# A change to a kernel

A Trainium2 kernel in Tile. Each change is traced through the code before it is run; then its result is given, and at the end why.

## The inputs

From the reference program:

~~~python
D_MODEL = 2048
BATCH = 1
SEQ = 256
DEPTH = 1
DEC_BATCH = 8
DEC_SEQ = 8
PAST_LEN = 1024
PAGE_SIZE = 128
D_CONV = D_MODEL // 2
CONV_WIDTH = 3
HEAD_DIM = 64
N_HEADS = (D_MODEL // 2) // HEAD_DIM
N_KV_HEADS = N_HEADS // 4
GROUP = N_HEADS // N_KV_HEADS
D_ATTN = N_HEADS * HEAD_DIM
D_KV = N_KV_HEADS * HEAD_DIM
WINDOW = 128
NUM_BUCKETS = 32
MAX_DISTANCE = 128
D_FF = -(-8 * D_MODEL // (3 * 256)) * 256
EPS = 1e-6
SPLIT_SIZES = (D_CONV, D_CONV, D_CONV, D_ATTN, D_KV, D_KV, D_MODEL, D_MODEL)
D_IN_PROJ = 3 * D_CONV + D_ATTN + 2 * D_KV + 2 * D_MODEL
kernel_name = 'hybrid_shortconv_swa_sink_decoder_step'
_drawn_inputs = setup_inputs
def setup_inputs(seed: int = 0) -> dict:
    key = jax.random.key(seed)
    ks = jax.random.split(key, 20)
    f32 = jnp.float32
    wc = min(WINDOW, PAST_LEN)
    def nrm(k, shape, scale):
        return jax.random.normal(k, shape, f32) * scale
    return {
        'x_prompt': nrm(ks[0], (BATCH, SEQ, D_MODEL), 1.0),
        'x_sample': nrm(ks[1], (DEC_BATCH, DEC_SEQ, D_MODEL), 1.0),
        'cache_k': nrm(ks[2], (DEPTH, DEC_BATCH, wc, N_KV_HEADS, HEAD_DIM), 1.0),
        'cache_v': nrm(ks[3], (DEPTH, DEC_BATCH, wc, N_KV_HEADS, HEAD_DIM), 1.0),
        'state_conv': nrm(ks[4], (DEPTH, DEC_BATCH, CONV_WIDTH - 1, D_CONV), 1.0),
        'rel_bias': nrm(ks[5], (NUM_BUCKETS, N_HEADS), 0.5),
        'w_in': nrm(ks[6], (DEPTH, D_MODEL, D_IN_PROJ), D_MODEL ** -0.5),
        'w_conv': nrm(ks[7], (DEPTH, CONV_WIDTH, D_CONV), CONV_WIDTH ** -0.5),
        'w_conv_out': nrm(ks[8], (DEPTH, D_CONV, D_MODEL), D_CONV ** -0.5),
        'sinks': nrm(ks[9], (DEPTH, N_HEADS), 0.5),
        'w_attn_out': nrm(ks[10], (DEPTH, D_ATTN, D_MODEL), D_ATTN ** -0.5),
        'w_o': nrm(ks[11], (DEPTH, D_MODEL, D_MODEL), D_MODEL ** -0.5),
        'g_mix': 1.0 + nrm(ks[12], (DEPTH, D_MODEL), 0.02),
        'g_ffn': 1.0 + nrm(ks[13], (DEPTH, D_MODEL), 0.02),
        'w_gate': nrm(ks[14], (DEPTH, D_MODEL, D_FF), D_MODEL ** -0.5),
        'w_up': nrm(ks[15], (DEPTH, D_MODEL, D_FF), D_MODEL ** -0.5),
        'w_down': nrm(ks[16], (DEPTH, D_FF, D_MODEL), D_FF ** -0.5),
        'g_final': 1.0 + nrm(ks[17], (D_MODEL,), 0.02),
    }
def setup_inputs(seed=0):
    import zlib
    import numpy as np
    out = dict(_drawn_inputs(seed))
    spreads = {}
    factors = {'sinks': 8.0, 'g_ffn': 4.149, 'g_final': 2.825}
    for name, (base, spread) in spreads.items():
        noise = np.random.default_rng([zlib.crc32(name.encode()), seed]).standard_normal(out[name].shape)
        drawn = base * np.exp(spread * noise) if base else spread * noise
        out[name] = __import__('jax').numpy.asarray(drawn.astype(out[name].dtype))
    for name, factor in factors.items():
        out[name] = (out[name] * factor).astype(out[name].dtype)
    return out
~~~

## The kernel

This version passes the check below. Parts that the changes do not touch are left out, as marked.

~~~python
import math
from contextlib import ExitStack
import concourse.bass as bass
import concourse.tile as tile
from concourse import mybir
from concourse._compat import with_exitstack
F32 = mybir.dt.float32
F32R = mybir.dt.float32r
AF = mybir.ActivationFunctionType
ALU = mybir.AluOpType
AX = mybir.AxisListType
PSUM = bass.MemoryType.PSUM
D = 2048
TP, NB, TS = 256, 8, 8
T = TP + NB * TS
DC = 1024
NH, NKV, HD, GRP = 16, 4, 64, 4
DKV = NKV * HD
WIN = 128
NBK = 32
FF = 5632
EPS = 1e-6
NEG = -1.0e30
P = 128
KC = D // P
CW = 256
KT = 4
O_B, O_C, O_H, O_Q = 0, DC, 2 * DC, 3 * DC
O_K = O_Q + NH * HD
O_V = O_K + DKV
O_GC = O_V + DKV
O_GA = O_GC + D
EL = 384
TOK = [(0, 128), (128, 128), (256, 64)]
PIECES = (16, 16, 12)
KP = 2
SW = 512
SUMS = ("T1", "T3", "T2", "T4")
@with_exitstack
def hybrid_layer(ctx: ExitStack, tc: tile.TileContext, a: dict, o: list):
# ... lines 41 to 43 left out
    cst = ctx.enter_context(tc.tile_pool(name="cst", bufs=1))
    early = ExitStack()
    wp = ctx.enter_context(tc.tile_pool(name="wp", bufs=3, side="right"))
    wk = [early.enter_context(tc.tile_pool(name="wk", bufs=2, side="right"))]
    more = []
    turn = {"wraw": 0, "whi": 0, "wlo": 0}
    ring = {"wraw": 4, "whi": 3, "wlo": 3}
    acc = ctx.enter_context(tc.tile_pool(name="acc", bufs=4, space=PSUM))
    aux = ctx.enter_context(tc.tile_pool(name="aux", bufs=4, space=PSUM))
    dr = ctx.enter_context(tc.tile_pool(name="dr", bufs=1, space=bass.MemoryType.DRAM))
    def ps_acc(name):
        return acc.tile([P, 512], F32, tag="acc", name=name)
    def ps_aux(name):
        return aux.tile([P, 512], F32, tag="aux", name=name)
    uid = [0]
    def u(s):
        uid[0] += 1
        return f"{s}_{uid[0]}"
    def after(*marks):
        es = ExitStack()
        for m in marks:
            es.enter_context(tc.issue_after(m.ins))
        return es
    UL = TP + 2 + NB * (TS + 2)
    def tmp(tag, name):
        return wk[0].tile([P, UL], F32, tag=tag, name=u(name))
    def ring_tile(tag, shape, dt):
        extra = {"wraw": 2, "whi": 1, "wlo": 1}[tag]
        i = turn[tag]
        turn[tag] = (i + 1) % (ring[tag] + (extra if more else 0))
        if i >= ring[tag]:
            return more[0].tile(shape, dt, tag=tag, name=u(tag), bufs=extra)
        return wp.tile(shape, dt, tag=tag, name=u(tag), bufs=ring[tag])
    def load_block(src, shape, behind=()):
        raw = ring_tile("wraw", shape, F32)
        n = src.shape[-1] // shape[-1]
        nc.sync.dma_start(raw[:, :n, :], src.rearrange("p (k n) -> p k n", k=n))
        hi, lo = ring_tile("whi", shape, F32R), ring_tile("wlo", shape, F32R)
        last["low"] = lo
        with after(*behind):
            split_to(hi[:, :n, :], lo[:, :n, :], raw[:, :n, :])
        return hi, lo
    def split_to(hi, lo, src):
        last["hi"] = nc.scalar.activation(hi, src, AF.Copy)
        last["lo"] = nc.vector.tensor_sub(lo, src, hi.bitcast(F32))
# ... lines 89 to 91 left out
    def tick():
        if side_work[0] is not None:
            with after(*(last[k] for k in ("hi", "lo", "mm") if k in last)):
                next(side_work[0], None)
    def product(wt, xh, xl, name):
        ps = [ps_acc(u(name)) for _ in range(2)]
        k0, nk, n = 0, wt.shape[0] * KT, KT
        for b in range(wt.shape[0]):
# ... lines 100 to 103 left out
            for k, c in order:
                kc = k0 + k
                for i, (w, x) in enumerate(((hi, xh), (hi, xl), (lo, xh))):
                    last["mm"] = nc.tensor.matmul(
                        ps[c][:, :T], w[:, k, c * P:(c + 1) * P], x(kc),
                        start=(kc == 0 and i == 0), stop=(kc == nk - 1 and i == 2),
                    )
            k0 += n
            while pending:
                with after(last["lo"]):
                    pending.pop(0)()
            tick()
        return ps
    def flip(ap):
        *rest, (step, n) = ap.ap
        return bass.AP(ap.tensor, ap.offset + (n - 1) * step, [*rest, (-step, n)])
    NP_ = FF // P // (2 * KP)
    w_s = {
        (n, g, i): dr.tile([P, KP * SW], F32, name=f"{n}_{g}_{i}")
        for n in SUMS for g in range(2) for i in range(NP_)
    }
    marks = cst.tile([1, 200], F32, name="marks")
    pace = cst.tile([1, 1], F32, name="pace")
    paced = [0]
    def at_pace():
        i = paced[0]
        paced[0] += 1
        nc.vector.tensor_copy(marks[:, i:i + 1], last["low"][0:1, 0, 0:1].bitcast(F32))
        return nc.gpsimd.tensor_copy(pace, marks[:, i:i + 1])
    def flat(ap):
        return ap.rearrange("p n -> (p n)").rearrange("(a b) -> a b", b=2048)
    def block(n, g, i):
        return w_s[n, g, i] if n in SUMS else w_d[n][g, i]
    def sum_steps():
        units = []
        k0 = 0
        for nf in PIECES:
            n = nf // (2 * KP)
            units += [(g, i) for g in range(2) for i in range(k0, k0 + n)]
            k0 += n
        stages = []
        for dst, first, second in (
            ("T1", "B11", "B12"), ("T3", "B22", "B12"), ("T2", "T1", "B22"), ("T4", "T2", "B21"),
        ):
            stages += [(dst, first, False), (dst, second, True)]
        for s in range(len(units) + len(stages) - 1):
            for x in reversed(range(len(stages))):
                if 0 <= s - x < len(units):
                    g, i = units[s - x]
                    yield stages[x], g, i
    sums = sum_steps()
    def sum_step():
        step = next(sums, None)
        if step is None:
            return
        (dst, src, add), g, i = step
        p = at_pace()
        with after(p):
            if add:
                nc.gpsimd.dma_start(flat(block(dst, g, i)), flat(block(src, g, i)), accum_op=ALU.add, max_dma_last_dim=8192)
            else:
                nc.gpsimd.dma_start(flat(block(dst, g, i)), flat(block(src, g, i)))
    ident = cst.tile([P, P], F32, name="ident")
    nc.gpsimd.memset(ident, 0.0)
# ... lines 168 to 171 left out
    busy = cst.tile([P, P], mybir.dt.bfloat16, name="busy")
    nc.vector.memset(busy, 1.0)
    ones = cst.tile([P, P], F32, name="ones")
    nc.vector.memset(ones, 1.0)
    st_sb = cst.tile([P, 8, 2 * NB], F32, name="st_sb")
    sink_bc = cst.tile([P, NH], F32, name="sink_bc")
    nsink = cst.tile([P, NH], F32, name="nsink")
    sink_s = cst.tile([P, 1], F32, name="sink_s")
    bias_s = cst.tile([P, WIN + TS], F32, name="bias_s")
    blk = cst.tile([64, NB], F32, name="blk")
    rb = cst.tile([P, T], F32, name="rb")
    rbsq = cst.tile([P, T], F32, name="rbsq")
    rbq = cst.tile([P, T], F32, name="rbq")
    def root_steps(v, s, r, out):
        nc.scalar.activation(r, v, AF.Abs_reciprocal_sqrt)
        nc.vector.scalar_tensor_tensor(s, r, -0.5, r, op0=ALU.mult, op1=ALU.mult)
        nc.vector.tensor_mul(s, s, v)
        nc.vector.scalar_tensor_tensor(out, s, 1.5, r, op0=ALU.add, op1=ALU.mult)
    xp = ctx.enter_context(tc.tile_pool(name="xp", bufs=1))
    xh_t = xp.tile([P, KC, T], F32R, tag="xh", name="xh_t")
    xl_t = xp.tile([P, KC, T], F32R, tag="xl", name="xl_t")
    first = xp.tile([P, 56 + KC * T], F32, tag="hT", name="first")
# ... lines 194 to 198 left out
    e_scr = dr.tile([NH, EL], F32, name="e_scr")
    def xh(kc):
        return xh_t[:, kc, :]
    def xl(kc):
        return xl_t[:, kc, :]
    def in_pair(i, name):
        return product(a["w_in"][i], xh, xl, name)
    zp = ExitStack()
    zz = zp.enter_context(tc.tile_pool(name="zz", bufs=1, side="right"))
    qs = zz.tile([P, 2, NB, GRP * TS], F32, name="qs")
    kT = zz.tile([P, 2, T], F32, name="kT")
    vT = zz.tile([P, 2, T], F32, name="vT")
    vn = [zz.tile([P, DKV], F32, name=f"vn{t}") for t in range(3)]
    pr_p = ExitStack()
    pr = pr_p.enter_context(tc.tile_pool(name="pr", bufs=1, side="right"))
    sp = ExitStack()
    st = sp.enter_context(tc.tile_pool(name="st", bufs=1))
    def x_load(c0, n, eng):
        eng.dma_start(hT[:, c0:c0 + n, :], a["x"][:, 56 + c0 * T:56 + (c0 + n) * T].rearrange("p (k t) -> p k t", k=n))
    nc.scalar.dma_start(first[:, 0:56 + T], a["x"][:, 0:56 + T])
    x_load(1, 1, nc.scalar)
    nc.scalar.activation(ones[0:1, 0:1], ones[0:1, 0:1], AF.Copy)
    wm = ps_aux("wm")
    for _ in range(9):
        nc.tensor.matmul(
            wm.rearrange("p (r n) -> p r n", r=4), busy, busy.unsqueeze(1).to_broadcast([P, 4, P]), start=True, stop=True
        )
    mark = {}
    def x_prep(kc):
        m1 = nc.scalar.activation(xh_t[:, kc, :], hT[:, kc, :], AF.Copy, scale=g_mix[:, kc:kc + 1])
        m2 = nc.vector.scalar_tensor_tensor(
            xl_t[:, kc, :], hT[:, kc, :], g_mix[:, kc:kc + 1], xh_t[:, kc, :].bitcast(F32),
            op0=ALU.mult, op1=ALU.subtract,
        )
        mark[kc] = (m1, m2)
    def square_step(k):
        sq = rbsq if k == 0 else tmp("tc", "sq")[:, :T]
        nc.scalar.activation(sq, hT[:, k, :], AF.Square)
        if k:
            nc.vector.tensor_add(rbsq, rbsq, sq)
    def norm_root(v, out):
        pb = ps_aux(u("pb"))
        nc.tensor.matmul(pb[:, :T], ones, rbsq, start=True, stop=True)
        nc.vector.tensor_scalar(v, pb[:, :T], 1.0 / D, EPS, op0=ALU.mult, op1=ALU.add)
        root_steps(v, rbsq, out, out)
    CK = 2 * DKV
    XA = {0: ((2, 1),), 1: ((3, 1),), 2: ((4, 2),), 3: ((6, 2),), 4: ((8, 2),), 5: ((10, 2),), 6: ((12, 4),)}
    def kv_product(tiles):
        ps = [ps_acc(u("kv")) for _ in range(4)]
        k0 = 0
        for i, n in enumerate(tiles):
# ... lines 250 to 252 left out
            raw = st.tile([P, 1, CK], F32, name=u("raw1")) if n == 1 else ring_tile("wraw", [P, 2, CK], F32)
            for h in range(1 if i else 2):
                hs_ = slice(h * DKV, h * DKV + DKV) if i == 0 else slice(0, CK)
                nc.sync.dma_start(raw[:, :n, hs_], a["w_kv"][:, k0:k0 + n, hs_])
            for c0, cn in XA.get(i, ()):
                x_load(c0, cn, nc.sync)
            hi, lo = ring_tile("whi", [P, 2, CK], F32R), ring_tile("wlo", [P, 2, CK], F32R)
            last["low"] = lo
            if i:
                with after(*mark[k0 + n - 1]):
                    split_to(hi[:, :n, :], lo[:, :n, :], raw[:, :n, :])
            else:
                halves = [slice(h * DKV, h * DKV + DKV) for h in range(2)]
                for h_ in halves:
                    cast = nc.vector.tensor_copy(hi[:, :n, h_], raw[:, :n, h_])
# ... lines 268 to 278 left out
            for k, c, m in steps:
                kc = k0 + k
                w, x = ((hi, xh), (hi, xl), (lo, xh))[m]
                last["mm"] = nc.tensor.matmul(
                    ps[c][:, :T], w[:, k, c * P:(c + 1) * P], x(kc),
                    start=(kc == 0 and m == 0), stop=(kc == KC - 1 and m == 2),
                )
            k0 += n
            tick()
        return ps
    rel = st.tile([NBK, NH], F32, name="rel")
    oh = st.tile([NBK, WIN], F32, name="oh")
    sk = a["sinks"]
    def start_rest():
        for _ in range(3):
# ... lines 294 to 301 left out
        with after(at_pace()):
            nc.gpsimd.dma_start(sink_bc, a["sinks_u"].partition_broadcast(P))
            nc.gpsimd.dma_start(sink_s, bass.AP(sk.tensor, sk.offset, [[1, NH], [0, TS], [1, 1]]))
            nc.gpsimd.dma_start(st_sb, a["state_conv"])
            nc.gpsimd.dma_start(blk, a["c_block"])
        square_step(next(todo))
        yield
        pe_ = ps_aux("pe_")
        nc.tensor.matmul(pe_[:NH, :WIN], rel, oh, start=True, stop=True)
        e_sb = st.tile([NH, EL], F32, name="e_sb")
        nc.vector.memset(e_sb, NEG)
# ... lines 313 to 322 left out
        nc.gpsimd.dma_start(
            bias_s, bass.AP(e_scr.tensor, e_scr.offset + WIN - TS, [[EL, NH], [1, TS], [1, WIN + TS]])
        )
        yield
# ... lines 327 to 329 left out
    def kv_out(c):
        dst = (kT if c < 2 else vT)[:, c % 2, :]
        if c % 2:
            nc.scalar.activation(dst, ps_kv[c][:, :T], AF.Copy)
        else:
            nc.vector.tensor_copy(dst, ps_kv[c][:, :T])
    for c in range(4):
# ... lines 337 to 339 left out
    yy = yp.enter_context(tc.tile_pool(name="yy", bufs=1))
    cv_h = yy.tile([P, 8, T], F32R, name="cv_h")
    cv_l = yy.tile([P, 8, T], F32R, name="cv_l")
    at_h = yy.tile([P, 8, T], F32R, name="at_h")
    at_l = yy.tile([P, 8, T], F32R, name="at_l")
    g18 = yy.tile([P, 8, 2 + 2 * NB], F32, name="g18")
    q_sb = pr.tile([P, 8, TP], F32, name="q_sb")
    def kv_natural(t):
        t0, tn = TOK[t]
        pk = ps_aux(u("pk"))
        for j in range(2):
            nc.tensor.transpose(pk[:tn, j * P:(j + 1) * P], vT[:, j, t0:t0 + tn], ident)
        nc.scalar.activation(vn[t][:tn, :], pk[:tn, 0:DKV], AF.Copy)
        if t == 1:
            nc.gpsimd.dma_start(nv_p[0, 0].rearrange("t h d -> t (h d)"), vn[1])
        elif t == 2:
            nc.gpsimd.dma_start(nv_s[0, :, WIN - TS:WIN].rearrange("b t h d -> b t (h d)"), vn[2][:tn, :])
    def cache_steps():
        for dst, s in ((nk_s, a["cache_k"]), (nv_s, a["cache_v"])):
            for b in range(0, NB, 4):
                yield (
                    dst[0, b:b + 4, 0:WIN - TS].rearrange("b t h d -> b (t h d)"),
                    s[0, b:b + 4, TS:WIN].rearrange("b t h d -> b (t h d)"),
                )
    PARTS = ((0, 0, WIN), (1, WIN, 3 * WIN))
    def bias_load(j, gp):
        bias = pr.tile([P, 4 * 2 * WIN], F32, tag="bias", name=u("bias"), bufs=2)
        bias = bias.rearrange("p (a g k) -> p a g k", a=2, g=2)
        for par in range(2):
            h0 = (2 * j + par) * GRP + gp * 2
            nc.gpsimd.dma_start(
                bias[:, par],
                bass.AP(e_scr.tensor, e_scr.offset + h0 * EL, [[1, P], [EL, 2], [1, 2 * WIN]]),
            )
        return bias
    def prompt_scores(j, gp, bias):
        s = pr.tile([P, 4, 3 * WIN], F32, tag="s", name=u("s"), bufs=1)
        ps0 = [ps_aux(u("ps0")) for _ in range(2)]
        ps1 = [ps_aux(u("ps1")) for _ in range(2)]
        for gi in range(2):
            for par in range(2):
                rows = slice(par * 64, par * 64 + 64)
                nc.tensor.matmul(
                    ps1[par][:, gi * 256:(gi + 1) * 256], q_sb[rows, j * 4 + gp * 2 + gi, WIN:2 * WIN],
                    kT[rows, j, 0:2 * WIN], start=True, stop=True,
                )
        for gi in range(2):
            for par in range(2):
                rows = slice(par * 64, par * 64 + 64)
                nc.tensor.matmul(
                    ps0[par][:, gi * WIN:(gi + 1) * WIN], q_sb[rows, j * 4 + gp * 2 + gi, 0:WIN],
                    kT[rows, j, 0:WIN], start=True, stop=True,
                )
        for par in range(2):
            nc.vector.tensor_add(
                s[:, par * 2:par * 2 + 2, WIN:3 * WIN], ps1[par].rearrange("p (g k) -> p g k", g=2),
                flip(bias[:, par]),
            )
            nc.vector.tensor_add(
                s[:, par * 2:par * 2 + 2, 0:WIN], ps0[par][:, 0:2 * WIN].rearrange("p (g k) -> p g k", g=2),
                flip(bias[:, par, :, 0:WIN]),
            )
        return s
    def prompt_softmax(j, gp, s):
        mx = wk[0].tile([P, 2, 4], F32, tag="mx", name=u("mx"))
        den = wk[0].tile([P, 2, 4], F32, tag="den", name=u("den"))
        es = wk[0].tile([P, 2, 4], F32, tag="es", name=u("es"))
        un = j * 2 + gp
        def heads(t):
            return t[:, un * 4:un * 4 + 4].unsqueeze(1).to_broadcast([P, 2, 4])
        for i, k0, k1 in PARTS:
            nc.vector.tensor_reduce(mx[:, i, :], s[:, :, k0:k1], axis=AX.X, op=ALU.max)
        nc.vector.scalar_tensor_tensor(
            mx, mx, -1.0, heads(nsink), op0=ALU.mult, op1=ALU.min,
        )
        nc.vector.tensor_add(es, heads(sink_bc), mx)
        for i, k0, k1 in PARTS:
            for n in range(4):
                nc.scalar.activation(
                    s[:, n, k0:k1], s[:, n, k0:k1], AF.Exp, bias=mx[:, i, n:n + 1],
                    accum_out=den[:, i, n:n + 1],
                )
        nc.scalar.activation(es, es, AF.Exp)
        return den, es
    def prompt_norm(s, den, es):
        nc.vector.tensor_add(den, den, es)
        nc.vector.reciprocal(den, den)
        for i, k0, k1 in PARTS:
            if i == 0:
                nc.vector.tensor_tensor(
                    s[:, :, k0:k1], s[:, :, k0:k1],
                    den[:, i, :].unsqueeze(2).to_broadcast([P, 4, k1 - k0]), op=ALU.mult,
                )
            else:
                for n in range(4):
                    nc.scalar.activation(s[:, n, k0:k1], s[:, n, k0:k1], AF.Copy, scale=den[:, i, n:n + 1])
    def turn_store(dst, src):
        for rb in range(4):
            nc.gpsimd.dma_start(
                dst[:, rb, :].rearrange("(c i) n -> i c n", i=32), src[rb * 32:rb * 32 + 32]
            )
    def prompt_turn(s):
        tb = pr.tile([P, 4, 3, 4, 32], F32, tag="pt_turn", name=u("pt_turn"), bufs=1)
        nc.vector.transpose(
            tb.rearrange("p c b n i -> p n b c i"), s.rearrange("p n (b c i) -> p n b c i", b=3, c=4)
        )
        d = dr.tile([P, 4, 3 * P], F32, name=u("p_d"))
        turn_store(d, tb.rearrange("p c b n i -> p c (b n i)"))
        return d
    def prompt_back(d):
        pt = pr.tile([P, 4, 3, 4, 32], F32, tag="pT", name=u("pT"), bufs=1)
        nc.gpsimd.dma_start(pt.rearrange("p q b n i -> p q (b n i)"), d)
        return pt
    def prompt_pv(j, gp, pt):
        po = ps_aux(u("po"))
        steps = ((0, 0, 0, True, True), (1, 0, 1, True, False), (1, 1, 2, False, True))
        for b, t, kb, st_, sp_ in steps:
            for par in range(2):
                kv = j * 2 + par
                nc.tensor.matmul(
                    po[par * 64:(par + 1) * 64, b * 256:(b + 1) * 256].rearrange("p (q n) -> p q n", q=4),
                    vn[t][:, kv * HD:(kv + 1) * HD],
                    pt[:, :, kb, par * 2:par * 2 + 2, :].rearrange("p q g i -> p q (g i)"),
                    start=st_, stop=sp_,
                )
        src = po.rearrange("p (q g i) -> p g q i", q=8, g=2)
        ch = j * 4 + gp * 2
        dh = at_h[:, ch:ch + 2, 0:TP].rearrange("p g (q i) -> p g q i", q=8)
        dl = at_l[:, ch:ch + 2, 0:TP].rearrange("p g (q i) -> p g q i", q=8)
        nc.scalar.activation(dh, src, AF.Copy)
        nc.vector.tensor_sub(dl, src, dh.bitcast(F32))
    def prompt_attention():
        units = [(j, gp) for j in range(2) for gp in range(2)]
        bias = {0: bias_load(*units[0])}
        sc, back, pts = {}, {}, {}
        yield
        for i in range(len(units) + 1):
            if i > 0:
                pts[i - 1] = prompt_back(back.pop(i - 1))
            if i < len(units):
                if i + 1 < len(units):
                    bias[i + 1] = bias_load(*units[i + 1])
                sc[i] = prompt_scores(*units[i], bias.pop(i))
            yield
            if i < len(units):
                den, es = prompt_softmax(*units[i], sc[i])
            yield
            if i < len(units):
                prompt_norm(sc[i], den, es)
            yield
            if i < len(units):
                back[i] = prompt_turn(sc.pop(i))
            yield
            if i > 0:
                prompt_pv(*units[i - 1], pts.pop(i - 1))
            yield
    W2 = WIN + TS
    def sample_attention(sm):
        kf = sm.tile([P, NB, 2, W2], F32, name="kf")
        cv = sm.tile([P, NB, DKV], F32, name="cvs")
        s = sm.tile([P, NB, W2], F32, name="s_s")
        for h in range(2):
            bs = slice(h * 4, h * 4 + 4)
            nc.gpsimd.dma_start(kf[:, bs, :, 0:WIN], a["c_keys"][:, bs])
        for h in range(2):
            bs = slice(h * 4, h * 4 + 4)
            nc.gpsimd.dma_start(cv[:, bs, :], a["cache_v"][0, bs].rearrange("b t h d -> t b (h d)"))
        for j in range(2):
            nc.vector.tensor_copy(
                kf[:, :, j, WIN:W2], kT[:, j, TP:T].rearrange("p (b t) -> p b t", b=NB)
            )
        yield
        yield
        for base, n in ((0, 3), (3, 3), (6, 2)):
            ps = ps_aux(u("pss"))
            for c in range(base, base + n):
                o0 = (c - base) * W2
                for kv in range(NKV):
                    j, par = kv // 2, kv % 2
                    rows = slice(par * 64, par * 64 + 64)
                    nc.tensor.matmul(
                        ps[kv * 32:(kv + 1) * 32, o0:o0 + W2], qs[rows, j, c, :], kf[rows, c, j, :],
                        start=True, stop=True,
                    )
            nc.vector.tensor_add(
                s[:, base:base + n, :], ps[:, 0:n * W2].rearrange("p (b k) -> p b k", b=n),
                flip(bias_s).unsqueeze(1).to_broadcast([P, n, W2]),
            )
        yield
        mx = wk[0].tile([P, NB], F32, tag="smx", name="smx")
        den = wk[0].tile([P, NB], F32, tag="sden", name="sden")
        es = wk[0].tile([P, NB], F32, tag="ses", name="ses")
        nc.vector.tensor_reduce(mx, s, axis=AX.X, op=ALU.max)
        nc.vector.tensor_scalar(mx, mx, sink_s, -1.0, op0=ALU.max, op1=ALU.mult)
        nc.vector.tensor_scalar(es, mx, sink_s, None, op0=ALU.add)
        yield
        for b in range(NB):
            nc.scalar.activation(
                s[:, b, :], s[:, b, :], AF.Exp, bias=mx[:, b:b + 1], accum_out=den[:, b:b + 1]
            )
        nc.scalar.activation(es, es, AF.Exp)
        yield
        nc.vector.tensor_add(den, den, es)
        nc.vector.reciprocal(den, den)
        nc.vector.tensor_tensor(s, s, den.unsqueeze(2).to_broadcast([P, NB, W2]), op=ALU.mult)
        pn = sm.tile([P, NB, TS], F32, name="pnew")
        nc.vector.tensor_copy(pn, s[:, :, WIN:W2])
        yield
        tw = sm.tile([P, 4, NB, 32], F32, name="tw")
# ... lines 549 to 551 left out
        tn_ = sm.tile([P, 2, 32], F32, name="tn")
        nc.vector.transpose(tn_, pn.rearrange("p (c b) t -> p c (b t)", c=2))
        d_w = dr.tile([P, 4, NB * 32], F32, name="d_w")
        d_n = dr.tile([64, 4, 32], F32, name="d_n")
# ... lines 556 to 559 left out
        ptw = sm.tile([P, 4, NB, 32], F32, name="ptw")
        nc.gpsimd.dma_start(ptw.rearrange("p r b i -> p r (b i)"), d_w)
        pns = sm.tile([64, P], F32, name="pns")
# ... lines 563 to 565 left out
        ptn = sm.tile([64, NB, P], F32, name="ptn")
        nc.vector.tensor_tensor(
            ptn, pns.unsqueeze(1).to_broadcast([64, NB, P]), blk.unsqueeze(2).to_broadcast([64, NB, P]),
            op=ALU.mult,
        )
        yield
        yield
        pos = [ps_aux(u("spo")) for _ in range(2)]
        for j in range(2):
            for par in range(2):
                kv = j * 2 + par
                nc.tensor.matmul(
                    pos[j][par * 64:(par + 1) * 64, 0:256].rearrange("p (b r) -> p b r", b=NB),
                    vn[2][:64, kv * HD:(kv + 1) * HD], ptn[:, :, kv * 32:(kv + 1) * 32],
                    start=True, stop=False,
                )
        for b in range(NB):
            for j in range(2):
                for par in range(2):
                    kv = j * 2 + par
                    nc.tensor.matmul(
                        pos[j][par * 64:(par + 1) * 64, b * 32:(b + 1) * 32],
                        cv[:, b, kv * HD:(kv + 1) * HD], ptw[:, kv, b, :],
                        start=False, stop=(b == NB - 1),
                    )
            if b % 4 == 3:
                yield
        for j in range(2):
            src = pos[j][:, 0:256].rearrange("p (b g t) -> p g b t", b=NB, g=GRP)
            dh = at_h[:, j * 4:j * 4 + 4, TP:T].rearrange("p g (b t) -> p g b t", b=NB)
            dl = at_l[:, j * 4:j * 4 + 4, TP:T].rearrange("p g (b t) -> p g b t", b=NB)
            nc.scalar.activation(dh, src, AF.Copy)
            nc.vector.tensor_sub(dl, src, dh.bitcast(F32))
        yield
    rooted = []
    def kv_work():
        norm_root(rbq, rb)
        rooted.append(True)
        nc.vector.tensor_scalar(rbq, rb, HD ** -0.5, None, op0=ALU.mult)
        nc.vector.tensor_mul(rbsq, rb, rb)
        yield
        for t in (vT, kT):
            nc.vector.tensor_mul(t, t, rb.unsqueeze(1).to_broadcast([P, 2, T]))
        yield
        for t in range(3):
            kv_natural(t)
        nc.gpsimd.dma_start(k_new, kT)
        yield
    def attention():
        yield from prompt_attention()
        pr_p.close()
        with tc.tile_pool(name="sm", bufs=1, side="right") as sm:
            yield from sample_attention(sm)
    def q_out(j, gp, ps):
        for c in range(2):
            g = gp * 2 + c
            nc.vector.tensor_mul(q_sb[:, j * 4 + g, :], ps[c][:, :TP], rbq[:, :TP])
            nc.vector.tensor_mul(
                qs[:, j, :, g * TS:(g + 1) * TS], ps[c][:, TP:T].rearrange("p (b t) -> p b t", b=NB),
                rbq[:, TP:T].rearrange("p (b t) -> p b t", b=NB),
            )
    held = []
    for j in range(2):
        for gp in range(2):
            ps = in_pair(j * 2 + gp, "q")
            held.append(lambda j=j, gp=gp, ps=ps: q_out(j, gp, ps))
            if rooted:
                pending.extend(held)
                held.clear()
    attended = attention()
    def middle_work():
        n = 0
        while True:
            next(attended, None)
            n += 1
            if n % 2 or n % 16 == 0:
                sum_step()
            yield
    side_work[0] = middle_work()
    for cp in range(4):
# ... lines 646 to 653 left out
        for c in range(2):
            ch = cp * 2 + c
            ue = tmp("tb", "ue")
            us = ue[:, TP + 2:UL].rearrange("p (b t) -> p b t", b=NB)
            nc.gpsimd.memset(ue[:, 0:2], 0.0)
            nc.gpsimd.tensor_copy(us[:, :, 0:2], st_sb[:, ch, :].rearrange("p (b j) -> p b j", b=NB))
            nc.vector.tensor_mul(ue[:, 2:TP + 2], ps[c][:, :TP], c_sb[c][:, :TP])
            nc.vector.tensor_mul(
                us[:, :, 2:], ps[c][:, TP:T].rearrange("p (b t) -> p b t", b=NB),
                c_sb[c][:, TP:T].rearrange("p (b t) -> p b t", b=NB),
            )
            nc.gpsimd.tensor_copy(g18[:, ch, 0:2], ue[:, TP:TP + 2])
            nc.gpsimd.tensor_copy(g18[:, ch, 2:].rearrange("p (b j) -> p b j", b=NB), us[:, :, TS:])
            cv = tmp("tc", "cv")
            n = UL - 2
            nc.scalar.activation(cv[:, :n], ue[:, 0:n], AF.Copy, scale=wcv[:, ch:ch + 1])
            for jj in (1, 2):
                nc.vector.scalar_tensor_tensor(
                    cv[:, :n], ue[:, jj:jj + n], wcv[:, jj * 8 + ch:jj * 8 + ch + 1], cv[:, :n],
                    op0=ALU.mult, op1=ALU.add,
                )
            cs = cv[:, TP + 2:UL].rearrange("p (b t) -> p b t", b=NB)[:, :, 0:TS]
            nc.gpsimd.tensor_tensor(cv[:, :TP], cv[:, :TP], rb[:, :TP], op=ALU.mult)
            nc.gpsimd.tensor_tensor(cs, cs, rb[:, TP:T].rearrange("p (b t) -> p b t", b=NB), op=ALU.mult)
            conv.append((cv, cs))
        ps = in_pair(12 + cp, "B")
        for c in range(2):
            ch = cp * 2 + c
            cv, cs = conv[c]
            t = tmp("td", "bc")
            nc.vector.tensor_mul(t[:, :TP], ps[c][:, :TP], cv[:, :TP])
            nc.vector.tensor_mul(
                t[:, TP:T].rearrange("p (b t) -> p b t", b=NB),
                ps[c][:, TP:T].rearrange("p (b t) -> p b t", b=NB), cs,
            )
            split_to(cv_h[:, ch, :], cv_l[:, ch, :], t[:, :T])
    nc.gpsimd.dma_start(g_new, g18)
    left = sum(1 for _ in attended)
# ... lines 692 to 695 left out
    mm = mp_.enter_context(tc.tile_pool(name="mm", bufs=1, side="right"))
    m_h = mm.tile([P, KC, T], F32R, name="m_h")
    m_l = mm.tile([P, KC, T], F32R, name="m_l")
    def gate_work():
        for dst, src in cache_steps():
            with after(at_pace()):
                nc.gpsimd.dma_start(dst, src)
            yield
            sum_step()
            yield
        while True:
            sum_step()
            yield
# ... lines 709 to 711 left out
    def sum_work(gap):
        while True:
            sum_step()
            for _ in range(gap):
                yield
    side_work[0] = gate_work()
    for mp in range(8):
# ... lines 719 to 727 left out
        for c in range(2):
            nc.vector.tensor_mul(sg["gc", c], ps[c][:, :T], sg["gc", c])
        ps = product(a["w_attn_out"][mp], lambda k: at_h[:, k, :], lambda k: at_l[:, k, :], "ya")
        for c in range(2):
            t = sg["ga", c]
# ... lines 733 to 736 left out
    hp = ctx.enter_context(tc.tile_pool(name="hp", bufs=1))
    rb2 = rbq
    hr = hp.tile([P, 2, D], F32, name="hr")
    hs = hp.tile([P, D], F32, name="hs")
    nc.gpsimd.memset(hs[64:, :], 0.0)
    hh_t = xp.tile([P, KC, T], F32R, tag="xh", name="hh_t")
    hl_t = xp.tile([P, KC, T], F32R, tag="xl", name="hl_t")
    h_d = dr.tile([T, D], F32, name="h_d")
    tp_ = ExitStack()
    turn_pool = tp_.enter_context(tc.tile_pool(name="tp", bufs=1))
    side_work[0] = sum_work(3)
    turned = []
    def h_turn(k):
        if k % 4 == 0:
            turned.append(turn_pool.tile([P, T // 32, 4 * 32], F32, tag="turned", name=u("turned"), bufs=2))
# ... lines 752 to 755 left out
        if k % 4 == 3:
            for q in range(4):
                c0 = q * 512 + (k // 4) * P
                nc.gpsimd.dma_start(
                    h_d[:, c0:c0 + P].rearrange("(b i) n -> i b n", i=32), tb[q * 32:q * 32 + 32]
                )
    for mp in range(8):
        ps = product(a["w_o"][mp], lambda k: m_h[:, k, :], lambda k: m_l[:, k, :], "wo")
        for c in range(2):
            k = mp * 2 + c
            nc.vector.tensor_add(hT[:, k, :], ps[c][:, :T], hT[:, k, :])
            nc.scalar.activation(hh_t[:, k, :], hT[:, k, :], AF.Copy, scale=g_ffn[:, k:k + 1])
            nc.vector.scalar_tensor_tensor(
                hl_t[:, k, :], hT[:, k, :], g_ffn[:, k:k + 1], hh_t[:, k, :].bitcast(F32),
# ... lines 770 to 776 left out
    more.append(ctx.enter_context(tc.tile_pool(name="wx", bufs=1, side="right")))
    wk[0] = ctx.enter_context(tc.tile_pool(name="wk2", bufs=2, side="right"))
    turn.update(wraw=0, whi=0, wlo=0)
    fp = ctx.enter_context(tc.tile_pool(name="fp", bufs=1))
    NK = max(PIECES) // 2
    a_h = fp.tile([P, 7, NK, P], F32R, name="a_h")
    a_l = fp.tile([P, 5, NK, P], F32R, name="a_l")
    sf = fp.tile([P, 8, P], F32, name="sf")
    xf = fp.tile([P, 3, 64], F32, name="xf")
    A_OF = {"P1": 0, "P2": 1, "Q4": 2, "Q5": 3, "P6": 4, "P7": 5, "Q3": 6}
    def staging():
        t = xp.tile([P, KC * T], F32R, tag="hT", name="stage")
        sa = t[:, 0:3 * NK * P].rearrange("p (v k n) -> p v k n", v=3, k=NK)
        al2 = t[:, 3 * NK * P:5 * NK * P].rearrange("p (v k n) -> p v k n", v=2, k=NK)
        return sa, al2
    made = []
    early_q4, held_q4, scales = [], [], []
    def a_parts(kk):
        sa, al2 = made[0]
        nc.vector.tensor_sub(sf[:, 3, :], sf[:, 7, :], sf[:, 2, :])
        nc.vector.tensor_sub(sf[:, 5, :], sf[:, 0, :], sf[:, 7, :])
        nc.vector.tensor_sub(sf[:, 4, :], sf[:, 3, :], sf[:, 0, :])
        nc.vector.tensor_add(sf[:, 6, :], sf[:, 1, :], sf[:, 4, :])
        nc.vector.tensor_sub(xf[:, 2, :], xf[:, 1, :], xf[:, 0, :])
        nc.scalar.activation(a_h[:, :, kk, :], sf[:, 0:7, :], AF.Copy)
        nc.vector.tensor_sub(a_l[:, :, kk, :], sf[:, 0:5, :], a_h[:, 0:5, kk, :].bitcast(F32))
        nc.vector.tensor_sub(al2[:, :, kk, :], sf[:, 5:7, :], a_h[:, 5:7, kk, :].bitcast(F32))
        nc.scalar.activation(sa[:, :, kk, 0:64], xf, AF.Copy)
        nc.vector.tensor_sub(sa[:, :, kk, 64:P], xf, sa[:, :, kk, 0:64].bitcast(F32))
    def a_store(c, ps, g):
        dst = sf[:, 0:8:7, :] if c == 0 else sf[:, 1:3, :]
        nc.vector.tensor_mul(
            dst, ps[:, 0:TP].rearrange("p (t n) -> p t n", t=2), g[:, 0:TP].rearrange("p (t n) -> p t n", t=2)
        )
        nc.vector.tensor_mul(xf[:, c, :], ps[:, TP:T], g[:, TP:T])
    usum = fp.tile([P, SW], F32, name="usum")
    STREAMS = {
# ... lines 814 to 816 left out
    ORDER = (("P1", "P6"), ("P2", "Q5"), ("P7",), ("Q3",), ("Q4",))
    LAST = (("P1", "P6"), ("P2", "P7"), ("Q3",), ("Q5",), ("Q4",))
    SHARED = {"a": ("P1", "P2"), "b": ("P7", "Q3")}
    def merge(prod, b, n1, n2):
        add, sub = nc.vector.tensor_add, nc.vector.tensor_sub
        both = b.unsqueeze(1).to_broadcast([P, 2, SW])
# ... lines 823 to 826 left out
        elif prod == "P1":
            nc.scalar.activation(usum, b, AF.Copy)
            add(hr[:, 0, n1], hr[:, 0, n1], b)
        elif prod == "P6":
# ... lines 831 to 836 left out
        elif prod == "P2":
            add(hr[:, 0, n1], hr[:, 0, n1], b)
        else:
            add(hr[:, 1, n1], hr[:, 1, n1], b)
    def down(g, k0, nk, done):
        sa, al2 = made[0]
        samp, ahead = {}, []
        n1 = slice(g * 2 * SW, (g * 2 + 1) * SW)
        n2 = slice((g * 2 + 1) * SW, (g * 2 + 2) * SW)
        ends = final[0] and g == 1
        for prods in LAST if ends else ORDER:
            bank = {prod: ps_acc(u(prod)) for prod in prods}
            pair = [bank[prods[0]], ps_acc(u("half"))] if ends and prods == ("Q4",) else None
            for prod in prods:
                side = STREAMS[prod][2]
                if side and side not in samp:
                    samp[side] = ps_aux(u("n" + side))
            for i in range(nk // KP):
                if ends and scales and i:
                    with after(last["lo"]):
                        t, ns = scales.pop(0)
                        scaled(hr[:, t, :], ns)
                if ends and prods == ("Q5",) and i == 1:
                    sample_whole(n1, n2)
                elif ends and prods == ("Q5",) and i == 2:
                    sample_root()
                for prod in prods:
                    name, xv, side = STREAMS[prod]
                    v = A_OF[prod]
                    if ahead:
                        hi, lo = ahead.pop(0)
                    else:
                        hi, lo = load_block(block(name, g, k0 // KP + i), [P, KP, SW])
                    if pair:
# ... lines 871 to 873 left out
                        for j, h in order:
                            kk = i * KP + j
                            xh_, xl_ = a_h[:, v, kk, :], a_l[:, v, kk, :]
                            for m, (x, w) in enumerate(((xh_, hi), (xl_, hi), (xh_, lo))):
                                last["mm"] = nc.tensor.matmul(
                                    pair[h][:, 0:256], x, w[:, j, h * 256:h * 256 + 256],
                                    start=(kk == 0 and m == 0), stop=(kk == nk - 1 and m == 2),
# ... lines 881 to 914 left out
            if final[0] and g == 0 and prods in ORDER[1:3]:
                i = len(early_q4)
                if not i:
                    held_q4.append(xp.tile([P, KC * T], F32R, tag="xl", name="held_q4"))
# ... lines 919 to 953 left out
    for piece, nf in enumerate(PIECES):
# ... lines 955 to 971 left out
        if piece == len(PIECES) - 1:
            final[0] = True
            assert next(sums, None) is None
            gt = xp.tile([P, KC * T], F32, tag="xh", name="gt")
# ... lines 976 to 988 left out
        HALF = -0.5 / D
        def gain_loads():
# ... lines 991 to 998 left out
            with after(at_pace()):
                for h in range(2):
# ... lines 1001 to 1003 left out
                    )
        def square(src, dst):
            return nc.scalar.activation(jk[:src.shape[0], :src.shape[-1]], src, AF.Square, accum_out=dst)
        def scaled(y, ns):
            return nc.vector.tensor_mul(y[:, ns], y[:, ns], gfb[:y.shape[0], ns])
        def rows_done(t, ns):
            c = ns.start // SW
            square(hr[:, t, ns], ssf[:, t, c:c + 1])
            scaled(hr[:, t, :], ns)
        def sample_sum(h, n1, n2):
            top, low = slice(h * 64, h * 64 + 64), slice(64 - h * 64, 128 - h * 64)
            ns = (n1, n2)[h]
            nc.gpsimd.dma_start(ysm[top, 0, :], hs[top, ns])
            nc.gpsimd.dma_start(ysm[top, 0, :], hs[low, ns], accum_op=ALU.add)
        def sample_part(g, src):
            square(src, ssf[:, 2, g:g + 1])
            nc.vector.tensor_mul(ysm[:, g, :], src, gs_[:, g, :])
        def sample_whole(n1, n2):
            pz = ps_aux(u("pz"))
            for h, ns in enumerate((n1, n2)):
                nc.tensor.matmul(
                    pz[h * 64:h * 64 + 64, :], sel[:, 0:64], hs[:, ns], start=True, stop=True
                )
            sample_part(1, pz)
# ... lines 1028 to 1043 left out
        def sample_root():
            pz = ps_aux("pzs")
            nc.tensor.matmul(pz[:, 0:2], sel, ssf[:, 2, 0:2], start=True, stop=True)
            r = root(2, pz[:, 0:2])
            ended.append(nc.scalar.activation(ysm[:, 0, :], ysm[:, 0, :], AF.Copy, scale=r))
            ended.append(nc.vector.tensor_scalar(ysm[:, 1, :], ysm[:, 1, :], r, None, op0=ALU.mult))
            ys = y_s.flatten_outer_dims().rearrange("t (g h n) -> t h g n", g=2, h=2)
            for h in range(2):
                nc.gpsimd.dma_start(ys[:, h], ysm[h * 64:h * 64 + 64])
        def before_last(n2):
            c = n2.start // SW
            nc.vector.memset(ssf[:, 1, c - 1:c], 0.0)
            s1 = small[:, 29:30]
            nc.vector.tensor_reduce(s1, ssf[:, 1, :], axis=AX.X, op=ALU.add)
            nc.vector.tensor_scalar(s1, s1, HALF, -0.5 * EPS, op0=ALU.mult, op1=ALU.add)
        def refine(v, s, r):
            first = nc.scalar.activation(r, v, AF.Abs_reciprocal_sqrt, scale=2.0)
            nc.vector.scalar_tensor_tensor(s, r, v, r, op0=ALU.mult, op1=ALU.mult)
            nc.vector.scalar_tensor_tensor(r, s, 1.5, r, op0=ALU.add, op1=ALU.mult)
            return first
        def mean(t, parts):
            s1, v1, s, r = [small[:, 16 + t * 4 + i:17 + t * 4 + i] for i in range(4)]
            nc.vector.tensor_reduce(s1, parts, axis=AX.X, op=ALU.add)
            return nc.vector.tensor_scalar(v1, s1, HALF, -0.5 * EPS, op0=ALU.mult, op1=ALU.add), (v1, s, r)
        def root(t, parts):
            _, vsr = mean(t, parts)
            refine(*vsr)
            return vsr[2]
# ... lines 1072 to 1116 left out
_IN = ['x', 'w_kv', 'w_in', 'w_conv_out', 'w_attn_out', 'w_o', 'w_gate', 'w_up', 'w_down', 'state_conv',
       'c_keys', 'cache_k', 'cache_v', 'rel_bias', 'sinks', 'sinks_u', 'g_final', 'c_onehot', 'c_block']
_OUTS = [(1, TP, D), (NB, TS, D), (1, 1, WIN, NKV, HD), (1, NB, WIN, NKV, HD), (1, NB, WIN, NKV, HD),
         (P, 2, T), (P, 8, 2 + 2 * NB)]
def _blocks(w):
    k, n = w.shape
    return w.reshape(k // (KT * P), KT, P, n // CW, CW).transpose(3, 0, 2, 1, 4).reshape(
        n // CW, k // (KT * P), P, KT * CW)
def _turned(np):
    return np.arange(D).reshape(KC, 4, 32).transpose(1, 0, 2).reshape(D)
# ... lines 1127 to 1154 left out
def _bucket(dist):
    half = NBK // 2
    if dist < half:
        return dist
    return min(half + int(math.log(dist / half) / math.log(WIN / half) * (NBK - half)), NBK - 1)
def _returned(o, np):
    y_p, y_s, nv_p, nk_s, nv_s, k_new, g_new = o
    y_p, y_s = (y.reshape(*y.shape[:-1], 4, KC, 32).swapaxes(-3, -2).reshape(y.shape) for y in (y_p, y_s))
    rows = k_new.transpose(2, 1, 0).reshape(T, NKV, HD)
    nk_s = np.concatenate([nk_s[:, :, :WIN - TS], rows[TP:].reshape(1, NB, TS, NKV, HD)], 2)
    conv = g_new.transpose(2, 1, 0).reshape(2 + 2 * NB, DC)
    return (y_p, y_s, rows[TP - WIN:TP].reshape(1, 1, WIN, NKV, HD), nv_p, conv[:2].reshape(1, 1, 2, DC),
            nk_s, nv_s, conv[2:].reshape(1, NB, 2, DC))
def kernel(**inputs):
# ... lines 1169 to 1182 left out
    for name in _IN:
        v = _np.ascontiguousarray(laid[name])
        arrays[f"in_{name}_dram"] = v
        args[name] = nc.dram_tensor(f"in_{name}_dram", v.shape, _mybir.dt.from_np(v.dtype), kind="ExternalInput").ap()
    for i, shape in enumerate(_OUTS):
        outs.append(nc.dram_tensor(f"out_{i}_dram", shape, F32, kind="ExternalOutput").ap())
# ... lines 1189 to 1193 left out
~~~

## The check

Each version is built for the chip and then run in the instruction-level simulator with its race detector on. The run must end, and the outputs must be finite and agree with the reference within bounds. A version can fail by a data race, a semaphore race, a deadlock, NaN or inf, wrong values, a read of memory that it has not written, or a refusal by the build. The simulator fills memory that was never written with NaN and refuses most reads of bytes that still belong to an earlier tile. Tile gives a tile its slot at its first write; tiles of one tag take their slots in the order in which the code first writes them, while other ready work may be reordered; a deadlock over slots is found when the kernel is built.

## Change 1, to the kernel above

~~~diff
--- before.py
+++ after.py
@@ -372,32 +372,29 @@
                 bass.AP(e_scr.tensor, e_scr.offset + h0 * EL, [[1, P], [EL, 2], [1, 2 * WIN]]),
             )
         return bias
-    def prompt_scores(j, gp, bias):
+    def prompt_scores(j, gp, bias, slim):
         s = pr.tile([P, 4, 3 * WIN], F32, tag="s", name=u("s"), bufs=1)
-        ps0 = [ps_aux(u("ps0")) for _ in range(2)]
-        ps1 = [ps_aux(u("ps1")) for _ in range(2)]
-        for gi in range(2):
-            for par in range(2):
-                rows = slice(par * 64, par * 64 + 64)
-                nc.tensor.matmul(
-                    ps1[par][:, gi * 256:(gi + 1) * 256], q_sb[rows, j * 4 + gp * 2 + gi, WIN:2 * WIN],
-                    kT[rows, j, 0:2 * WIN], start=True, stop=True,
-                )
-        for gi in range(2):
-            for par in range(2):
-                rows = slice(par * 64, par * 64 + 64)
-                nc.tensor.matmul(
-                    ps0[par][:, gi * WIN:(gi + 1) * WIN], q_sb[rows, j * 4 + gp * 2 + gi, 0:WIN],
-                    kT[rows, j, 0:WIN], start=True, stop=True,
-                )
+        wide = [ps_aux(u("wide")) for _ in range(2)]
+        def score(par, b, gi):
+            rows = slice(par * 64, par * 64 + 64)
+            n = (b + 1) * WIN
+            nc.tensor.matmul(
+                (slim, wide)[b][par][:, gi * n:gi * n + n], q_sb[rows, j * 4 + gp * 2 + gi, b * WIN:(b + 1) * WIN],
+                kT[rows, j, 0:n], start=True, stop=True,
+            )
+        for b in range(2):
+            for gi in range(2):
+                for par in range(2):
+                    score(par, b, gi)
         for par in range(2):
             nc.vector.tensor_add(
-                s[:, par * 2:par * 2 + 2, WIN:3 * WIN], ps1[par].rearrange("p (g k) -> p g k", g=2),
+                s[:, par * 2:par * 2 + 2, 0:WIN], slim[par][:, 0:2 * WIN].rearrange("p (g k) -> p g k", g=2),
+                flip(bias[:, par, :, 0:WIN]),
+            )
+        for par in range(2):
+            nc.vector.tensor_add(
+                s[:, par * 2:par * 2 + 2, WIN:3 * WIN], wide[par].rearrange("p (g k) -> p g k", g=2),
                 flip(bias[:, par]),
-            )
-            nc.vector.tensor_add(
-                s[:, par * 2:par * 2 + 2, 0:WIN], ps0[par][:, 0:2 * WIN].rearrange("p (g k) -> p g k", g=2),
-                flip(bias[:, par, :, 0:WIN]),
             )
         return s
     def prompt_softmax(j, gp, s):
@@ -450,49 +447,58 @@
         pt = pr.tile([P, 4, 3, 4, 32], F32, tag="pT", name=u("pT"), bufs=1)
         nc.gpsimd.dma_start(pt.rearrange("p q b n i -> p q (b n i)"), d)
         return pt
-    def prompt_pv(j, gp, pt):
-        po = ps_aux(u("po"))
+    def prompt_pv(j, gp, pt, slim):
         steps = ((0, 0, 0, True, True), (1, 0, 1, True, False), (1, 1, 2, False, True))
         for b, t, kb, st_, sp_ in steps:
             for par in range(2):
                 kv = j * 2 + par
                 nc.tensor.matmul(
-                    po[par * 64:(par + 1) * 64, b * 256:(b + 1) * 256].rearrange("p (q n) -> p q n", q=4),
+                    slim[b][par * 64:(par + 1) * 64, 256:512].rearrange("p (q n) -> p q n", q=4),
                     vn[t][:, kv * HD:(kv + 1) * HD],
                     pt[:, :, kb, par * 2:par * 2 + 2, :].rearrange("p q g i -> p q (g i)"),
                     start=st_, stop=sp_,
                 )
-        src = po.rearrange("p (q g i) -> p g q i", q=8, g=2)
+    def prompt_out(j, gp, slim):
         ch = j * 4 + gp * 2
-        dh = at_h[:, ch:ch + 2, 0:TP].rearrange("p g (q i) -> p g q i", q=8)
-        dl = at_l[:, ch:ch + 2, 0:TP].rearrange("p g (q i) -> p g q i", q=8)
-        nc.scalar.activation(dh, src, AF.Copy)
-        nc.vector.tensor_sub(dl, src, dh.bitcast(F32))
+        for b in range(2):
+            src = slim[b][:, 256:512].rearrange("p (q g i) -> p g q i", q=4, g=2)
+            dh, dl = (
+                a[:, ch:ch + 2, b * P:b * P + P].rearrange("p g (q i) -> p g q i", q=4) for a in (at_h, at_l)
+            )
+            nc.scalar.activation(dh, src, AF.Copy)
+            nc.vector.tensor_sub(dl, src, dh.bitcast(F32))
     def prompt_attention():
         units = [(j, gp) for j in range(2) for gp in range(2)]
         bias = {0: bias_load(*units[0])}
         sc, back, pts = {}, {}, {}
         yield
         for i in range(len(units) + 1):
+            slim = [ps_aux(u("slim")) for _ in range(2)]
+            out = i > 1 and units[i - 2]
+            if out:
+                prompt_pv(*out, pts.pop(i - 2), slim)
+            if i < len(units):
+                if i + 1 < len(units):
+                    bias[i + 1] = bias_load(*units[i + 1])
+                sc[i] = prompt_scores(*units[i], bias.pop(i), slim)
+            if out:
+                prompt_out(*out, slim)
             if i > 0:
                 pts[i - 1] = prompt_back(back.pop(i - 1))
             if i < len(units):
-                if i + 1 < len(units):
-                    bias[i + 1] = bias_load(*units[i + 1])
-                sc[i] = prompt_scores(*units[i], bias.pop(i))
+                yield
+                den, es = prompt_softmax(*units[i], sc[i])
+                yield
+                prompt_norm(sc[i], den, es)
+                yield
+                back[i] = prompt_turn(sc.pop(i))
+                yield
             yield
-            if i < len(units):
-                den, es = prompt_softmax(*units[i], sc[i])
-            yield
-            if i < len(units):
-                prompt_norm(sc[i], den, es)
-            yield
-            if i < len(units):
-                back[i] = prompt_turn(sc.pop(i))
-            yield
-            if i > 0:
-                prompt_pv(*units[i - 1], pts.pop(i - 1))
-            yield
+        yield
+        slim = [ps_aux(u("slim")) for _ in range(2)]
+        prompt_pv(*units[-1], pts.pop(len(units) - 1), slim)
+        prompt_out(*units[-1], slim)
+        yield
     W2 = WIN + TS
     def sample_attention(sm):
         kf = sm.tile([P, NB, 2, W2], F32, name="kf")
@@ -588,8 +594,7 @@
                         cv[:, b, kv * HD:(kv + 1) * HD], ptw[:, kv, b, :],
                         start=False, stop=(b == NB - 1),
                     )
-            if b % 4 == 3:
-                yield
+        yield
         for j in range(2):
             src = pos[j][:, 0:256].rearrange("p (b g t) -> p g b t", b=NB, g=GRP)
             dh = at_h[:, j * 4:j * 4 + 4, TP:T].rearrange("p g (b t) -> p g b t", b=NB)
~~~

### Trace

1. The hunks in order.
- `prompt_scores`: takes `slim` (two aux tiles from the caller) in place of `ps0`; `wide` replaces `ps1`; the b=0 matmuls now come first; the adds into `s` are regrouped.
- `prompt_pv`: no `po`; writes `slim[b][..., 256:512]`. The new `prompt_out` evacuates into `at_h`/`at_l`.
- `prompt_attention`: allocates `slim` per trip, runs pv for unit i-2, moves `prompt_back` later, changes the yields, adds a tail. Tags aux (bufs=4), pT, s, pt_turn (bufs=1), bias (bufs=2).
- `sample_attention`: two yields inside the b loop become one after it.

2. Score indices. For b=0, n=128: `slim[par][:, gi*128:gi*128+128]`, q columns 0:128, `kT[rows, j, 0:128]`, equal to the old `ps0`. For b=1, n=256: `wide[par][:, gi*256:...]`, q 128:256, kT 0:256, equal to the old `ps1`. The adds read `slim[par][:, 0:256]` into `s[..., 0:WIN]` and `wide[par]` into `s[..., WIN:3*WIN]` with the same flipped bias. Each has one PSUM input and one SBUF input. Values match.

3. PV indices. The old output was `po[par rows, b*256:(b+1)*256]`, read as q=8, g=2, i=32, so token = q*32+i and b selects tokens b*128 onward. The new `src` is `slim[b][:, 256:512]` with q=4, and the destination is `b*P:b*P+P` with q=4. Same mapping. Both par halves write partitions 0:64 and 64:128, so all 128 x 256 read values are written first. The generator variable `a` shadows the argument only inside the generator expression.

4. Written-bits: does a score matmul break the pv accumulation? In `slim[1]` step (1,0,1) starts for par 0 and par 1, in different quadrants; step (1,1,2) accumulates directly after. The Trainium skill, PSUM — Partial Sum Buffer, states that a first matmul clears bits over the bank but not data, and that matmuls complete in program order. The code writes all six pv matmuls before the scores, and they touch the same tile, so the clear comes after the group has closed. The pv data in 256:512 stays readable for `prompt_out`, and the scores write only 0:256.

5. Row tiles sharing a bank? The same page warns that TensorE writes from different row tiles into one bank collide. Score matmuls with par 0 read partitions 0:64 and write `slim[0]`/`wide[0]`; par 1 reads 64:128 and writes `slim[1]`/`wide[1]`. No bank gets both row tiles, as `[b][par]` picks the tile by par. The new neighbour is different: a pv matmul with K=128, M=64 is followed in the same bank by a score matmul with K=64, M=128. The last pv matmul writes `slim[1]` partitions 64:128; the first score writes `slim[0]`, the second `slim[1]` from row tile 64. The pv matmul spans all 128 array rows, so its row group overlaps that of the score; the Trainium skill, TensorE: Matmul & The Clock Gate, describes concurrent matmuls for tiles in distinct row or column groups. These two overlap in rows and columns of the array, so they are not such a pair. This remains the least familiar access.

6. Aux slots by trip.
- i=0, 1: `out` is false. First writes: slim0, slim1, wide0, wide1, four slots of four. The adds are their last readers and need `s` (freed by the transpose of unit i-1) and bias; neither needs an aux tile.
- i=2, 3: pv writes slim0, slim1 first, then wide0, wide1. Still four. slim is released after `prompt_out`.
- i=4: slim for unit 2 only, two slots.
- tail: two new slim tiles for unit 3.
All writes and reads of one trip's tiles sit in one step without a yield, so none of them is held across a yield. The earlier aux users `pb` and `pk` are read where they are written, and later ones wait on releases that depend only on earlier work.

7. The pT slot, bufs=1: can the next load wait on a pv that waits on it?
- i=1: `prompt_back(back[0])` gives pt0; `back[0]` was set at the end of i=0.
- i=2: pv reads pt0, then `prompt_back(back[1])` writes pt1.
- i=3: pv reads pt1, load pt2.
- i=4: pv reads pt2, load pt3 from `back[3]`, set at the end of i=3.
- tail: pv reads pt3.
Every reader precedes the next first write in code order; this is why `prompt_back` moved below pv. Each `pts.pop` and `back.pop` finds its key. Units 0, 1, 2 are finished at i=2, 3, 4 and unit 3 in the tail, so all eight channels of `at_h[:, :, 0:TP]` are written.

8. Other tags. `bias_load` for i+1 precedes the scores of i as before: two live tiles of two slots. `s` for trip i is written after the transpose of i-1. The gpsimd queue now has the bias load ahead of `prompt_back`; the bias slot frees on the adds of unit i-1, which need nothing later. No cycle appears.

9. ScalarE and VectorE on one bank. `prompt_out` reads `slim[b]` on ScalarE while the VectorE adds read columns 0:256 of the same bank. Both lie within one tile, where Tile serialises pairs of engines on a bank. `tensor_sub` also depends on `dh`, written by the activation. The pv writes and the later score writes precede all readers in code order, so no read lands between matmuls.

10. Yield counts. Old prompt part: 1 + 5 x 5 = 26. New: 1, then five for each of i=0..3 (four inner, one outer) = 20, one for i=4, then two in the tail: 24. The sample part loses two yields (b=3, b=7) and gains one. The total falls by three. `left = sum(1 for _ in attended)` drains whatever remains before `at_h` is used in the `ya` product. The lines after `left` are left out, as are the parts of the cp loop that fix the tick count, so any check on `left` cannot be tested. `sum_step` pacing follows n in `middle_work`, not the yields, and is unchanged. `pr_p.close()` comes two ticks earlier, still after the last use of `pr` tiles. `pos` is now held across one yield rather than two.

11. First reads. The first pv moves later (i=2), well after `kv_natural` writes `vn`. The first scores stay after one yield, so their order against `q_out` is unchanged. No SBUF tile is added.

12. Weighing. Indices, accumulation flags, slot counts and the pT rotation all close on printed lines. No certain fault was found. The riskiest new access is the score matmul with `start=True` into a `slim` bank that holds finished pv results; it is closed by `prompt_pv(*out, pts.pop(i - 2), slim)` standing before `prompt_scores` and by the disjoint columns `256:512` against `0:256`. The residual risks are a bank conflict report on the mixed matmul shapes and an unseen check on `left`. The forecast is a pass.

Verdict before the run: it passes the check (chance of passing: 77 in 100).

### Result

The version passed the check. It also gave the right result on a Trainium2 chip.

## Why change 1 passed

A near version failed with a data race:

~~~text
PsumBankConflict: PSUM bank conflict (core 0): PE WRITE(slim_123_1197) and the earlier PE WRITE(slim_123_1197) both use PSUM bank 6, partitions 0-31, and nothing orders them: the earlier instruction is PE instruction #653 and engine PE is only synchronized with PE instructions through #578. PSUM collision: two Tensor Engine matmuls from different row tiles (stationary operands at SBUF partitions 64 and 0, tiling mode 64x128) write the same PSUM bank quadrant (partitions 0-127 and 0-127) without ordering. The PE array runs different row tiles of one tiling mode concurrently; on trn2 this is NRT error 1004 (PSUM_COLLISION) at 4 or more fp32 columns per matmul and silently wrong sums at 1-2 col [cut]
~~~

From that version to this one (the hunks that bear on the fault; 4 others are left out):

~~~diff
--- before.py
+++ after.py
@@ -373,18 +373,23 @@
             )
         return bias
-    def prompt_scores(j, gp, bias):
+    def prompt_scores(j, gp, bias, slim):
         s = pr.tile([P, 4, 3 * WIN], F32, tag="s", name=u("s"), bufs=1)
         wide = [ps_aux(u("wide")) for _ in range(2)]
-        slim = ps_aux(u("slim"))
         def score(par, b, gi):
             rows = slice(par * 64, par * 64 + 64)
             n = (b + 1) * WIN
-            c0 = gi * n if b else (par * 2 + gi) * n
             nc.tensor.matmul(
-                (wide[par] if b else slim)[:, c0:c0 + n], q_sb[rows, j * 4 + gp * 2 + gi, b * WIN:(b + 1) * WIN],
+                (slim, wide)[b][par][:, gi * n:gi * n + n], q_sb[rows, j * 4 + gp * 2 + gi, b * WIN:(b + 1) * WIN],
                 kT[rows, j, 0:n], start=True, stop=True,
             )
-        for step in ((0, 1, 0), (1, 0, 0), (1, 0, 1), (0, 1, 1), (1, 1, 0), (0, 0, 0), (1, 1, 1), (0, 0, 1)):
-            score(*step)
+        for b in range(2):
+            for gi in range(2):
+                for par in range(2):
+                    score(par, b, gi)
+        for par in range(2):
+            nc.vector.tensor_add(
+                s[:, par * 2:par * 2 + 2, 0:WIN], slim[par][:, 0:2 * WIN].rearrange("p (g k) -> p g k", g=2),
+                flip(bias[:, par, :, 0:WIN]),
+            )
         for par in range(2):
             nc.vector.tensor_add(
@@ -471,12 +474,17 @@
         yield
         for i in range(len(units) + 1):
-            if i > 1:
-                prompt_pv(*units[i - 2], pts.pop(i - 2))
+            slim = [ps_aux(u("slim")) for _ in range(2)]
+            out = i > 1 and units[i - 2]
+            if out:
+                prompt_pv(*out, pts.pop(i - 2), slim)
+            if i < len(units):
+                if i + 1 < len(units):
+                    bias[i + 1] = bias_load(*units[i + 1])
+                sc[i] = prompt_scores(*units[i], bias.pop(i), slim)
+            if out:
+                prompt_out(*out, slim)
             if i > 0:
                 pts[i - 1] = prompt_back(back.pop(i - 1))
             if i < len(units):
-                if i + 1 < len(units):
-                    bias[i + 1] = bias_load(*units[i + 1])
-                sc[i] = prompt_scores(*units[i], bias.pop(i))
                 yield
                 den, es = prompt_softmax(*units[i], sc[i])
~~~

The easiest break is in the score matmuls. `rows = slice(par * 64, par * 64 + 64)` makes par 0 and par 1 different row tiles, and each writes all 128 partitions. The Trainium skill, PSUM — Partial Sum Buffer, states that TensorE writes from different row tiles of one tiling mode into one bank and quadrant collide unless software orders them. The message agrees.

The near version had one `slim = ps_aux(u("slim"))` with `c0 = gi * n if b else (par * 2 + gi) * n`. Par 0 wrote columns 0:256 and par 1 wrote 256:512 of one bank. The message names `slim_123_1197`, bank 6 and stationary partitions 64 and 0. The pair is likely `(1, 0, 1)` or `(1, 0, 0)` against `(0, 0, 0)`. Disjoint columns and the `wide` matmuls between them gave no ordering. Each matmul writes 128 columns, above the message's 4; that version on a chip is not run.

Here `slim = [ps_aux(u("slim")) for _ in range(2)]` and `(slim, wide)[b][par]` give each row tile its own bank, as `ps0[par]` did in the original kernel. The pv matmuls sharing those banks contract over all 128 rows, another tiling mode. They close before any score's `start=True` and use columns 256:512.

The trace in hindsight. Step 5 decided it: `[b][par]` picks the tile by par, so no bank receives both row tiles, which is the fault of the near version. Step 12 ranked another access as riskiest, the `start=True` score after pv, which step 4 had closed. The yield counts recount to 26 and 24, and the total falls by three. Step 10 left a check on `left` open because its lines are left out, and step 5 inferred that the pv and score pair cannot run concurrently. The pass shows that neither doubt raised a failure, and the chip run gave right values.

To carry over. When PSUM tiles are merged or reused to save banks, list for each bank the operand start partition and the output partitions of every matmul that writes it. Two row tiles of one tiling mode that write the same quadrant need separate banks or explicit ordering, whatever their columns or their spacing in issue order.
